# A change to a kernel

A Trainium2 kernel in raw Bass. Each change is traced through the code before it is run; then its result is given, and at the end why.

## The inputs

From the reference program:

~~~python
D_MODEL = 1024
BATCH = 1
SEQ = 256
DEPTH = 1
D_MIX = D_MODEL
ATTN_HEAD_DIM = 64
ATTN_HEADS = (D_MIX // 2) // ATTN_HEAD_DIM
ATTN_KV_HEADS = 2
ATTN_WIDTH = ATTN_HEADS * ATTN_HEAD_DIM
ATTN_KV_WIDTH = ATTN_KV_HEADS * ATTN_HEAD_DIM
WINDOW = 128
BLOCK = 128
ROPE_THETA = 10000.0
GLA_HEADS = 4
GLA_WIDTH = D_MIX - ATTN_WIDTH
GLA_DV = GLA_WIDTH // GLA_HEADS
GLA_DK = GLA_DV // 2
GLA_QK_WIDTH = GLA_HEADS * GLA_DK
GLA_GATE_RANK = 16
GLA_GATE_TAU = 16.0
GLA_CHUNK = 64
D_FF = 2816
PLE_DIM = 256
EPS = 1e-6
IN_SIZES = (ATTN_WIDTH, ATTN_KV_WIDTH, ATTN_KV_WIDTH,
            GLA_QK_WIDTH, GLA_QK_WIDTH, GLA_WIDTH, GLA_GATE_RANK, GLA_WIDTH)
D_IN = sum(IN_SIZES)
DEPTH_2 = 2
N_AB_LAYERS = (DEPTH_2 + 1) // 2
N_C_LAYERS = DEPTH_2 // 2
M_HEADS = 4
M_QK_DIM = 64
M_V_DIM = 128
M_CHUNK = 64
GATE_SOFTCAP = 15.0
G_HEADS = 4
G_K_DIM = 128
G_V_DIM = 128
G_CHUNK = 64
SHORT_CONV = 4
C_HEADS = 8
C_K_DIM = D_MODEL // C_HEADS
C_V_DIM = D_MODEL // C_HEADS
C_CHUNK = 32
def setup_inputs(seed=0):
    out = dict(first_inputs(seed))
    for name, value in second_inputs(seed + 1).items():
        if name != "x":
            out[name + "_2"] = value
    return out
def setup_inputs(seed=0):
    import zlib
    import numpy as np
    out = dict(_drawn_inputs(seed))
    spreads = {}
    factors = {'q_norm': 6.104,
     'k_norm': 5.215,
     'attn_sinks': 31.34,
     'ple_gate_norm': 3.801,
     'ffn_conv_b_2': 2.739}
    for name, (base, spread) in spreads.items():
        noise = np.random.default_rng([zlib.crc32(name.encode()), seed]).standard_normal(out[name].shape)
        drawn = base * np.exp(spread * noise) if base else spread * noise
        out[name] = __import__('jax').numpy.asarray(drawn.astype(out[name].dtype))
    for name, factor in factors.items():
        out[name] = (out[name] * factor).astype(out[name].dtype)
    return out
~~~

## The kernel

This version passes the check below. Parts that the changes do not touch are left out, as marked.

~~~python
from contextlib import ExitStack
import numpy as np
import concourse.bass as bass
from concourse import mybir
F32 = mybir.dt.float32
F32R = mybir.dt.float32r
U32 = mybir.dt.uint32
ALU = mybir.AluOpType
ACT = mybir.ActivationFunctionType
AX_X = mybir.AxisListType.X
P = 128
SEQ = 256
NT = SEQ // P
D = 1024
KC = D // P
# ... lines 16 to 19 left out
BANK = 512
# ... lines 21 to 62 left out
    def after(self, name):
        if self.numbered is None:
            return self.sem("pe_done"), 1
        s, n = self.numbered[name]
        return self.sem(s), n
def build(nc, A, out, numbered, stop=None):
    const_at, _ = shape_constants()
    ctx = ExitStack()
    with ctx:
        steps = Steps(nc, ctx, numbered)
        after = steps.after
        def sb(name, shape, dt=F32):
            return ctx.enter_context(nc.sbuf_tensor(name, shape, dt))
        def sem(name):
            return ctx.enter_context(nc.semaphore(name))
# ... lines 78 to 80 left out
        xh = sb("xh", [P, KC, SEQ], F32R)
        xl = sb("xl", [P, KC, SEQ], F32R)
# ... lines 83 to 87 left out
        small = sb("small", [P, 1792])
        zero_r = sb("zero_r", [P, P], F32R)
        arena = sb("arena", [P, 13824])
        psum = ctx.enter_context(nc.psum_tensor("psum", [P, 8, BANK], F32))
# ... lines 92 to 100 left out
        def bank(b, a=0, n=BANK):
            return psum[:, b, a:a + n]
# ... lines 103 to 108 left out
        nrm = arena[:, 11776:13824].rearrange("p (t d) -> p t d", t=NT)
# ... lines 110 to 114 left out
        lo_done = sem("lo_done")
        used = sem("used")
# ... lines 117 to 141 left out
        def pool_gain(pool, name):
# ... lines 143 to 146 left out
            for v in GAINS[n][1]:
                pool.dma_start(gain[:, n % 2, at:at + v.shape[0]], v.partition_broadcast(P)).then_inc(gains_in[n % 2], 16)
# ... lines 149 to 161 left out
        first_slot, total_slots = {}, 0
        for part, slots in PARTS:
            first_slot[part] = total_slots
            total_slots += slots
        def sp_slot(sp, s, i, shape, parts):
            if not (isinstance(i, int) and s + RING * i < RING):
                sp.wait_ge(lo_done, 2 * (s - RING) + 2 + 2 * RING * i)
# ... lines 169 to 198 left out
        def split_hi(act, p, shape=(4, 512), i=0):
            if p % 2 == 0:
                act.wait_ge(loaded[(p // 2) % RING], 32 * (p // 2 // RING + 1) + 32 * i)
            if not (isinstance(i, int) and p + 2 * RING * i < RING):
                act.wait_ge(used, p - RING + 1 + 2 * RING * i)
            r, hi, _ = piece_of(p, shape)
            nc.scalar.activation(hi, r, ACT.Copy).then_inc(hi_done, 1)
        def split_lo(dve, p, shape=(4, 512), i=0):
            dve.wait_ge(hi_done, p + 1 + 2 * RING * i)
            r, hi, lo = piece_of(p, shape)
            nc.vector.tensor_tensor(lo, r, hi.bitcast(F32), ALU.subtract).then_inc(lo_done, 1)
        def weights(p, a, b):
            return (whi[:, p % RING, 0:a * b].rearrange("p (a b) -> p a b", a=a),
                    wlo[:, p % RING, 0:a * b].rearrange("p (a b) -> p a b", a=a))
        def three(pe_out, sh, sl, mh, ml, start, stop):
            nc.tensor.matmul(pe_out, sh, mh, start=start, stop=False, skip_group_check=True)
            nc.tensor.matmul(pe_out, sh, ml, start=False, stop=False, skip_group_check=True)
            return nc.tensor.matmul(pe_out, sl, mh, start=False, stop=stop, skip_group_check=True)
        def pe_turn(pe, X, t, b, to, tile, ready):
            pe.wait_ge(*after(ready))
            for c in range(4):
                last = nc.tensor.transpose(bank(to, c * P, P), tile[:, t, b * BANK + c * P:b * BANK + c * P + P], ident)
            last.then_inc(*steps.did("pe", f"{X}.T{t}{b}"))
        def turned(t, b, at):
            return (bank(at).rearrange("p (c t) -> p c t", c=4),
                    xh[:, 4 * b:4 * b + 4, t * P:t * P + P], xl[:, 4 * b:4 * b + 4, t * P:t * P + P])
        def act_turn(act, X, t, b, at):
            src, hi, _ = turned(t, b, at)
            act.wait_ge(*after(f"{X}.T{t}{b}"))
            nc.scalar.activation(hi, src, ACT.Copy).then_inc(*steps.did("act", f"{X}.xh{t}{b}"))
        def dve_turn(dve, X, t, b, at):
            src, hi, lo = turned(t, b, at)
            dve.wait_ge(*after(f"{X}.xh{t}{b}"))
            nc.vector.tensor_tensor(lo, src, hi.bitcast(F32), ALU.subtract).then_inc(*steps.did("dve", f"{X}.xl{t}{b}"))
        half_power = few.take(64)
        junk, junk2 = few.take(1), few.take(1)
        def pool_rstd(pool, name, total, n, count, scratch):
            nc.gpsimd.tensor_scalar(scratch, total, 1.0 / count, EPS, ALU.mult, ALU.add)\
                .then_inc(*steps.did("pool", f"{name}.mean"))
            pool.wait_ge(*after(f"{name}.mean"))
# ... lines 239 to 241 left out
        POST = {"abo": "abp", "ffn2": "ffn2p", "hgo": "hgp", "ffn3": "ffn3p"}
        BANKS = [(t, b) for t in range(NT) for b in range(2)]
        sums = {}
        def row_sums(X):
            if X not in sums:
                sums[X] = (few.take(4), few.take(NT), few.take(NT))
            return sums[X]
        def cut(tile, t, b):
            return tile[:, t, b * BANK:b * BANK + BANK]
        def product_ready(prev, t, b):
            if (t, b) == (1, 1):
                return used, 2 * (first_slot[prev] + dict(PARTS)[prev])
            return after(f"{prev}.acc{t}{b}")
        def act_squares(act, src, total, t, b, done):
# ... lines 256 to 270 stand in the diff
                for b in range(2):
                    wait_h(act, prev, t, b)
                    act_squares(act, cut(h, t, b), total, t, b, f"{X}.ss{t}{b}")
            def scale(t, b):
                act.wait_ge(*after(f"{X}.r{t}"))
                act.wait_ge(*after(f"{X}.w{t}{b}"))
# ... lines 277 to 287 stand in the diff
                act_turn(act, X, 1, b, 2 + b)
        def wait_h(eng, prev, t, b):
            if prev == "x":
                if b == 0:
                    eng.wait_ge(x_in[t], 16)
# ... lines 293 to 303 stand in the diff
                        .then_inc(*steps.did("pool", f"{Y_}.{ss}m{t}"))
                    pool.wait_ge(*after(f"{Y_}.{ss}{t}1"))
                    pool.wait_ge(*after(f"{Y_}.{ss}m{t}"))
                    nc.gpsimd.tensor_scalar(m, total[:, 2 * t + 1:2 * t + 2], 1.0 / D, m, ALU.mult, ALU.add)\
                        .then_inc(*steps.did("pool", f"{Y_}.{ss}n{t}"))
                    pool.wait_ge(*after(f"{Y_}.{ss}n{t}"))
                    nc.gpsimd.tensor_tensor(r[:, t:t + 1], m, half_power[:, 0:1], ALU.pow)\
                        .then_inc(*steps.did("pool", f"{Y_}.{'pr' if ss == 'ps' else 'r'}{t}"))
        def dve_between(dve, prev, X):
            def product_gain(t, b):
                g = gain_of(dve, POST[prev])
                dve.wait_ge(*after(f"{prev}.ps{t}{b}"))
                nc.vector.tensor_tensor(cut(nrm, t, b), bank(2 * t + b), g[:, b * BANK:b * BANK + BANK], ALU.mult)\
                    .then_inc(*steps.did("dve", f"{prev}.p{t}{b}"))
            def gated(t, b):
                dve.wait_ge(*after(f"ple.g{t}{b}"))
                nc.vector.tensor_tensor(cut(sgm, t, b), cut(sgm, t, b), cut(emb, t, b), ALU.mult).then_inc(*steps.did("dve", f"ple.m{t}{b}"))
# ... lines 321 to 326 left out
            def add(t):
                for b in range(2):
# ... lines 329 to 336 left out
                    elif prev == "ple":
                        dve.wait_ge(*after(f"ple.m{t}{b}"))
# ... lines 339 to 342 left out
            def gained(t, b):
                g = gain_of(dve, X)
                dve.wait_ge(*after(f"{X}.ss{t}{b}"))
# ... lines 346 to 353 left out
            if prev == "x":
# ... lines 355 to 358 left out
                for t, b in BANKS:
                    dve_turn(dve, X, t, b, 2 * t + b)
                return
            if prev in POST or prev == "ple":
                prepare(1)
# ... lines 364 to 387 stand in the diff
                for n, (hi, lo) in enumerate(parts):
                    if (t, b) == (0, 0):
                        pe.wait_ge(lo_done, p + n + 1)
                    wh, wl = weights(p + n, 1, D)
                    last = three(bank(2 * t + b), hi[:, tok], lo[:, tok], wh[:, 0, col], wl[:, 0, col],
                                 start=(start and n == 0), stop=(n == len(parts) - 1))
                    if (t, b) == (1, 1):
# ... lines 395 to 436 stand in the diff
                    kc = 2 * k + kk
# ... lines 438 to 447 stand in the diff
                pe_piece(pe, p + c, hidh[:, q, c, :], hidl[:, q, c, :], False, i)
        def ffn_loop(eng, body):
            body(0)
            with eng.Fori(1, GROUPS // 2) as i:
# ... lines 452 to 460 stand in the diff
                for half in range(2):
                    q = p + 4 + 6 * half
                    pe_gate_up(pe, n, i * 2 + half + 1, (half + 1) % 2, q, i)
# ... lines 464 to 470 left out
        def act_hidden(act, n, g, q, p, i):
            G0 = n * GROUPS
            first = isinstance(g, int) and g == 0
            act.wait_ge(used, p + 2 * RING * i - (0 if first else 2))
            if n < 2:
                nc.scalar.activation(sg[:, q], psum[:, 4 + 2 * q:6 + 2 * q, 0:256], ACT.Silu).then_inc(sg_ready, 1)
# ... lines 477 to 508 left out
        def act_hid_hi(act, n, g, q, p, i):
            act.wait_ge(hp_ready, g + n * GROUPS + 1)
            if not (isinstance(g, int) and g < 2):
                act.wait_ge(used, p - 6 + 2 * RING * i)
# ... lines 513 to 539 left out
        def dve_ffn(dve, n, following):
# ... lines 541 to 557 left out
            first_pieces(split_lo, dve, following, (0, 1))
            dve_hid_lo(dve, n, g, 0)
            if n == 1:
                dve_turn_p(dve)
# ... lines 562 to 567 stand in the diff
                    first, shape = (2 * first_slot["emb"], (2, D)) if st == "ple" else (2 * first_slot["ab"], (8, 16))
                    split(eng, first + k, shape if k < 2 else (4, 512) if st == "ab" else (2, D))
                else:
                    split(eng, 2 * first_slot[st] + k)
        ALL = slice(None)
# ... lines 573 to 606 left out
        def piece_at(part, u):
            return 2 * (first_slot[part] + 2 * u)
# ... lines 609 to 616 left out
        eT = arena[:, 0:3072].rearrange("p (s k n) -> p s k n", s=3, k=8)
        a_ss, a_r = few.take(20), few.take(20)
# ... lines 619 to 628 stand in the diff
            pe_unit(pe, piece_at(X, 2), columns=[(0, bank(5, 0, 256), True), (128, bank(5, 256, 256), False)],
                    rows=[(256, 272, [bank(6, 0, 16), bank(6, 16, 16)], (True, False))], shape=(4, 272))
        def act_a_rows(act):
            act.wait_ge(used, piece_at("mix0", 2))
            sq = sqa.rearrange("p (t n) -> p t n", t=NT)
            nc.scalar.activation(sq[:, :, 0:512], psum[:, 0:2, :], ACT.Square).then_inc(*steps.did("act", "a.sq"))
            nc.scalar.activation(sq[:, :, 512:640], psum[:, 2:4, 0:128], ACT.Square).then_inc(*steps.did("act", "a.sk"))
            nc.scalar.activation(av, psum[:, 2:4, 128:256], ACT.Copy).then_inc(*steps.did("act", "a.v"))
        def pool_a(pool):
            pool.wait_ge(*after("a.ss"))
            pool_rstd(pool, "a.r", a_ss, 20, 64, a_r)
        def dve_a_sums(dve):
            sq = sqa.rearrange("p (t n) -> p t n", t=NT)
            ss = a_ss.rearrange("p (t k) -> p t k", t=NT)
            dve.wait_ge(*after("a.sk"))
            nc.vector.tensor_reduce(ss, sq.rearrange("p t (k d) -> p t k d", d=64), AX_X, ALU.add)\
                .then_inc(*steps.did("dve", "a.ss"))
        def dve_a_rows(dve):
# ... lines 647 to 663 left out
            for name, n, out_, heads in (("k", kn, kr, 2), ("q", qn, qr, 8)):
# ... lines 665 to 668 left out
                lo, hi = slice(0, 32), slice(32, 64)
                dve.wait_ge(*after(f"a.{name}g"))
                nc.vector.tensor_tensor(o[:, :, :, lo], v[:, :, :, lo], c, ALU.mult).then_inc(*steps.did("dve", f"a.{name}1"))
                nc.vector.tensor_tensor(o[:, :, :, hi], v[:, :, :, hi], c, ALU.mult).then_inc(*steps.did("dve", f"a.{name}2"))
                if name == "q":
                    dve.wait_ge(*after("a.kr"))
                nc.vector.tensor_tensor(t_, v[:, :, :, hi], s, ALU.mult).then_inc(*steps.did("dve", f"a.{name}3"))
                dve.wait_ge(*after(f"a.{name}3"))
                nc.vector.tensor_tensor(o[:, :, :, lo], o[:, :, :, lo], t_, ALU.subtract).then_inc(*steps.did("dve", f"a.{name}4"))
                dve.wait_ge(*after(f"a.{name}4"))
                nc.vector.tensor_tensor(t_, v[:, :, :, lo], s, ALU.mult).then_inc(*steps.did("dve", f"a.{name}5"))
                dve.wait_ge(*after(f"a.{name}5"))
                nc.vector.tensor_tensor(o[:, :, :, hi], o[:, :, :, hi], t_, ALU.add).then_inc(*steps.did("dve", f"a.{name}r"))
# ... lines 682 to 697 left out
        def act_a_turned(act):
            act.wait_ge(*after("a.T"))
            nc.scalar.activation(rows(qT), psum[:, 0:2, :], ACT.Copy).then_inc(*steps.did("act", "a.qT"))
# ... lines 701 to 704 left out
        def pe_a_scores(pe):
            for name in ("a.qT", "a.kT", "g.q", "g.k", "g.glr"):
                pe.wait_ge(*after(name))
            for par in range(2):
                part = slice(64 * par, 64 * par + 64)
# ... lines 710 to 852 left out
        def dve_g_sum(dve):
# ... lines 854 to 856 left out
            for c in range(2):
                part = slice(c * 256, c * 256 + 256)
# ... lines 859 to 872 left out
        def dve_level_l(dve, X, n, half, q, k, e, l, ready=()):
# ... lines 874 to 887 left out
        def pe_g_levels(pe):
            for t in range(NT):
                pe_turn(pe, "mix0o", t, 0, t, mix, "a.mix1")
            for n in range(len(ALL_LEVELS) + 1):
# ... lines 892 to 902 left out
                for par in range(2):
                    part = slice(64 * par, 64 * par + 64)
                    for c in range(2):
# ... lines 906 to 909 left out
                        for t in range(NT):
                            tok = slice(c * 256 + t * P, c * 256 + t * P + P)
# ... lines 912 to 916 left out
        def dve_g_put(dve, n):
            dve.wait_ge(*after(f"g.P{n}"))
            if n == 0:
                nc.vector.tensor_copy(g_cross, psum[:, 4:6, 0:256]).then_inc(*steps.did("dve", "g.put0"))
# ... lines 921 to 931 left out
        def dve_g_levels(dve):
            for n, half in enumerate(ALL_LEVELS):
                ready = ["g.b", "g.q"] if n == 0 else [f"g.l{n - 1}"]
# ... lines 935 to 953 left out
        def act_g_gate(act):
            act.wait_ge(used, piece_at("mix0o", 0))
# ... lines 956 to 975 left out
        def dve_g_out(dve):
# ... lines 977 to 987 left out
            for t in range(NT):
                nc.vector.tensor_tensor(mix[:, t, 512:1024], osq[:, t * 512:t * 512 + 512], sil[:, t, :], ALU.mult)\
                    .then_inc(*steps.did("dve", f"mix0o.n{t}"))
# ... lines 991 to 1021 left out
        def act_mix0(act):
# ... lines 1023 to 1039 left out
            out_splits(split_hi, act, "mix0o", (4, 5))
            act_heads(act, "g", psum[:, 4:6, :], osq.rearrange("p (t n) -> p t n", t=NT), "g.O")
            out_splits(split_hi, act, "mix0o", (6,))
# ... lines 1043 to 1049 stand in the diff
            dve_params(dve)
            split4(split_lo, dve, M(1), which=(2, 3))
            split4(split_lo, dve, M(2), (4, 272))
            dve_a_sums(dve)
            split4(split_lo, dve, M(3), which=(0, 1))
# ... lines 1055 to 1067 left out
            out_splits(split_lo, dve, "mix0o", (4, 5))
            dve_g_out(dve)
# ... lines 1070 to 1076 stand in the diff
                    last = nc.tensor.transpose(bank(6, c * 256 + t * P, P), p_rows[:, t, c * P:c * P + P], ident)
            last.then_inc(*steps.did("pe", "emb.T"))
        def act_turn_p(act):
            act.wait_ge(*after("emb.T"))
            act.wait_ge(used, 2 * (first_slot["emb"] - 1))
            nc.scalar.activation(hidh[:, 1], bank(6).rearrange("p (c t) -> p c t", c=2), ACT.Copy).then_inc(*steps.did("act", "emb.xh"))
        def dve_turn_p(dve):
            dve.wait_ge(*after("emb.xh"))
            nc.vector.tensor_tensor(hidl[:, 1], bank(6).rearrange("p (c t) -> p c t", c=2), hidh[:, 1].bitcast(F32), ALU.subtract)\
                .then_inc(*steps.did("dve", "emb.xl"))
        def pe_ple(pe):
            pe.wait_ge(*after("emb.xl"))
            p = 2 * first_slot["emb"]
            for c in range(2):
                pe.wait_ge(lo_done, p + c + 1)
                wh, wl = weights(p + c, 1, D)
                for t, b in BANKS:
                    tok, col = slice(t * P, t * P + P), slice(b * BANK, b * BANK + BANK)
# ... lines 1095 to 1104 stand in the diff
        def act_ple(act):
            total = emb_sums[0]
            act.wait_ge(used, 2 * first_slot["ple"])
# ... lines 1108 to 1116 stand in the diff
            for t in range(NT):
                pool.wait_ge(*after(f"emb.ss{t}"))
                pool_rstd(pool, f"emb.r{t}", total[:, t:t + 1], 1, D, r[:, t:t + 1])
# ... lines 1120 to 1132 stand in the diff
        Y = {"dk": arena[:, 0:1024], "dq": arena[:, 1024:2048], "dv": arena[:, 2048:3072], "mqk": arena[:, 8192:9216]}
        krow, qrow, vb = arena[:, 3072:4096], arena[:, 4096:5120], arena[:, 5120:6144]
# ... lines 1135 to 1148 left out
        def spread_heads(a, t=None):
            return a.rearrange("p (t k) -> p t k", k=4).unsqueeze(3).broadcast_to([P, a.shape[1] // 4, 4, P])
        def conv_banks(name):
            return {"mqk": (0, 1), "dk": (0, 1), "dq": (6, 7), "dv": (0, 1)}[name]
        def conv_tap(name, k, c):
            if name == "mqk":
# ... lines 1155 to 1165 stand in the diff
            for c in range(4):
                last = nc.scalar.activation(Y[name][:, c * 256:c * 256 + 256], bank(b[c // 2], (c % 2) * 256, 256), ACT.Identity,
# ... lines 1168 to 1178 left out
                last.then_inc(*steps.did("dve", f"{name}.c{k}"))
        def act_conv_silu(act, name):
# ... lines 1181 to 1199 stand in the diff
            z, src = by_t(gz), bank(7, 0, 32).rearrange("p (t n) -> p t n", t=NT)
            b = spread["ab_m_gate_bias_2"].unsqueeze(1).broadcast_to([P, NT, 8])
# ... lines 1202 to 1233 left out
        def pe_gate_sums(pe):
# ... lines 1235 to 1250 left out
            pe.wait_ge(*after("gate.col"))
# ... lines 1252 to 1256 left out
        def dve_gate_rows(dve):
            dve.wait_ge(*after("gate.cum"))
            nc.vector.tensor_copy(gcum, bank(7, 0, 16)).then_inc(*steps.did("dve", "gate.col"))
            dve.wait_ge(*after("gate.col"))
# ... lines 1261 to 1295 left out
        def dve_m_v(dve):
            dve.wait_ge(used, ab_p["mv"] + 4)
# ... lines 1298 to 1301 left out
        def pe_m_scores(pe):
# ... lines 1303 to 1305 left out
            for par in range(2):
                part = slice(64 * par, 64 * par + 64)
# ... lines 1308 to 1347 left out
        def dve_m_norm(dve):
            dve.wait_ge(*after("m.sq"))
            nc.vector.tensor_reduce(m_ss, m_sq.rearrange("p (k d) -> p k d", d=P), AX_X, ALU.add).then_inc(*steps.did("dve", "m.ss"))
# ... lines 1351 to 1409 left out
        def dve_delta_matrices(dve):
            dve.wait_ge(*after("dE"))
            for name, b, dst in (("dNT", 2, dNT), ("dat", 4, dat)):
                dve.wait_ge(*after(f"{name}.p"))
                nc.vector.tensor_tensor(by_t(dst), psum[:, b:b + 2, :], by_t(dE), ALU.mult).then_inc(*steps.did("dve", name))
# ... lines 1415 to 1434 left out
        def act_delta_start(act):
            for name, dst, b in (("dN", dN, 0), ("dX", dX, 2)):
                act.wait_ge(*after(f"{name}.T"))
                nc.scalar.activation(by_t(dst), psum[:, b:b + 2, :], ACT.Copy).then_inc(*steps.did("act", name))
# ... lines 1439 to 1503 left out
        def dve_delta_out(dve):
# ... lines 1505 to 1528 left out
            nc.vector.tensor_reduce(d_ss, d_sq.rearrange("p (k d) -> p k d", d=P), AX_X, ALU.add).then_inc(*steps.did("dve", "d.ss"))
# ... lines 1530 to 1534 left out
            dve.wait_ge(*after("ab.last"))
            for t in range(NT):
                nc.vector.tensor_tensor(mix[:, t, 512:1024], mix[:, t, 512:1024], gtmp[:, t * 512:t * 512 + 512], ALU.mult)\
                    .then_inc(*steps.did("dve", f"abo.n{t}"))
        def pe_ab(pe):
# ... lines 1540 to 1548 left out
            pe.wait_ge(*after("dq.c0"))
# ... lines 1550 to 1569 left out
        def pe_turn_after(pe):
            for k in range(4):
                if k == 0:
                    pe.wait_ge(*after("d.o1"))
                pe_out(pe, "abo", k)
            for t in range(NT):
                pe_turn(pe, "abo", t, 1, 6 + t, mix, f"abo.n{t}")
# ... lines 1577 to 1585 stand in the diff
            S("dk", (0,))
            act_conv_silu(act, "mqk")
# ... lines 1588 to 1606 left out
            act.wait_ge(*after("m.ss"))
            act.wait_ge(*after("m.n"))
            act.wait_ge(used, ab_p["mo"] + 4)
            act.wait_ge(*after("dk.ss"))
            nc.scalar.activation(by_t(arena[:, 9216:10240]), psum[:, 6:8, :], ACT.Sigmoid).then_inc(*steps.did("act", "m.sig"))
            nc.scalar.activation(dE, dE0, ACT.Copy).then_inc(*steps.did("act", "dE"))
            S("dg", (0, 1, 2))
            for name, dst, b in (("kT2", kT2, 4), ("kbT", kbT, 2), ("qT2", qT2, 6)):
                act.wait_ge(*after(f"{name}.T"))
                nc.scalar.activation(rows(dst), psum[:, b:b + 2, :], ACT.Copy).then_inc(*steps.did("act", name))
# ... lines 1617 to 1619 left out
            act.wait_ge(used, ab_p["dg"] + 4)
            act.wait_ge(*after("dat"))
            nc.scalar.activation(by_t(gtmp), psum[:, 6:8, :], ACT.Silu).then_inc(*steps.did("act", "d.gate"))
# ... lines 1623 to 1627 left out
            nc.scalar.activation(by_t(d_sq), mix[:, :, 512:1024], ACT.Square).then_inc(*steps.did("act", "d.osq"))
            out_splits(split_hi, act, "abo", (5,))
# ... lines 1630 to 1642 stand in the diff
            dve_m_v(dve)
            dve_gate_rows(dve)
# ... lines 1645 to 1677 left out
            for n in range(len(SOLVE)):
                dve_delta_level(dve, n)
                if n in (3, 4):
                    out_splits(split_lo, dve, "abo", (n - 3,))
            for t in range(NT):
                dve_turn(dve, "abo", t, 0, 6 + t)
            dve_delta_out(dve)
# ... lines 1685 to 1691 stand in the diff
            pool_delta(pool)
            next_gain(pool, gains)
        HW = 4 * SEQ
# ... lines 1695 to 1703 left out
        hu = lambda n: piece_at("hg", n)
# ... lines 1705 to 1726 left out
        def act_h_forget(act, u):
            act.wait_ge(used, hu(u) + 4)
# ... lines 1729 to 1755 left out
        def act_h_q(act, u):
            act.wait_ge(used, hu(2 + u) + 4)
            nc.scalar.activation(hq[u], wide2(4 + 2 * u), ACT.Silu).then_inc(*steps.did("act", f"hq{u}"))
        def act_h_v(act, u):
            act.wait_ge(used, hu(4 + u) + 4)
            act.wait_ge(*after("hg.T11"))
            nc.scalar.activation(mix[:, :, 512 * u:512 * u + 512], psum[:, 4 + 2 * u:6 + 2 * u, :], ACT.Copy, scale=float(P) ** -0.5)\
                .then_inc(*steps.did("act", f"hv{u}"))
        def act_h_gate(act, u):
            act.wait_ge(used, hu(6 + u) + 4)
# ... lines 1766 to 1773 stand in the diff
            X = f"h{u}"
            if n >= 2:
                pe.wait_ge(*after(f"{X}.put{n - 2}"))
            elif u == 1:
# ... lines 1778 to 1807 left out
        def dve_h_levels(dve, u, pieces):
            X = f"h{u}"
            for n, half in enumerate(ALL_LEVELS):
                if n == 0:
                    ready = [f"hb{u}", f"hq{u}", f"hk{u}", "hb1", "hk1"] if u == 0 else ["h0.l7", "hq1"]
                else:
                    ready = [f"{X}.l{n - 1}"]
# ... lines 1815 to 1836 left out
        def act_h_square(act, u):
            act.wait_ge(*after(f"h{u}.O"))
            nc.scalar.activation(by_t(h_sq[u]), psum[:, 6:8, :], ACT.Square).then_inc(*steps.did("act", f"ho{u}.sq"))
        def pool_h(pool, u):
            pool.wait_ge(*after(f"ho{u}.ss"))
            pool_rstd(pool, f"ho{u}.r", h_ss[u], 8, P, h_r[u])
        def dve_h_sums(dve, u):
            dve.wait_ge(*after(f"ho{u}.sq"))
            nc.vector.tensor_reduce(h_ss[u], h_sq[u].rearrange("p (k d) -> p k d", d=P), AX_X, ALU.add).then_inc(*steps.did("dve", f"ho{u}.ss"))
# ... lines 1846 to 1850 left out
        def dve_h_out_gate(dve, u):
            m = mix[:, :, 512 * u:512 * u + 512]
            dve.wait_ge(*after(f"ho{u}.n"))
# ... lines 1854 to 1862 stand in the diff
            pe.wait_ge(*after("hq0"))
            for n in range(4):
# ... lines 1865 to 1892 left out
        def act_hg(act):
# ... lines 1894 to 1925 left out
            for t in range(NT):
                act_turn(act, "hgo", t, 0, 4 + t)
            out_splits(split_hi, act, "hgo", (0, 1))
            act_h_square(act, 1)
            out_splits(split_hi, act, "hgo", (2, 3, 4, 5))
# ... lines 1931 to 1937 stand in the diff
            dve_bounds(dve)
            S(1, (1, 2, 3))
# ... lines 1940 to 1969 left out
            out_splits(split_lo, dve, "hgo", (2, 3))
            dve_h_out_norm(dve, 1)
            dve_h_out_gate(dve, 1)
            out_splits(split_lo, dve, "hgo", (4, 5))
# ... lines 1974 to 1980 stand in the diff
            pool.wait_ge(*after("h0.O"))
            nc.gpsimd.memset(h_at, 0.0).then_inc(*steps.did("pool", "h1.at0"))
            pool_h(pool, 0)
            g = gain_of(pool, "hgh")
            for u in range(2):
                a = by_t(h_sil[u])
                pool.wait_ge(*after(f"hs{u}"))
                nc.gpsimd.tensor_tensor(a, a, g[:, 512 * u:512 * u + 512].unsqueeze(1).broadcast_to([P, NT, 512]), ALU.mult)\
                    .then_inc(*steps.did("pool", "hg.last" if u else "hs0.g"))
# ... lines 1990 to 2045 left out
        STAGES = ["ffn0", "mix0", "ffn1", "ple", "ab", "ffn2", "hg", "ffn3"]
# ... lines 2047 to 2053 stand in the diff
        def _(sp):
            for st in stages:
                if st.startswith("ffn"):
# ... lines 2057 to 2069 left out
        def _(pool):
# ... lines 2071 to 2074 left out
            for prev, st in steps_of:
# ... lines 2076 to 2091 left out
                if st == "ab":
                    pool_ab(pool, gains)
                if st == "hg":
                    pool_hg(pool, gains)
# ... lines 2096 to 2106 stand in the diff
                    act_mix0(act)
                if st == "ple":
                    act_ple(act)
                if st == "ab":
                    act_ab(act)
                if st == "hg":
                    act_hg(act)
        @block.vector
# ... lines 2115 to 2125 stand in the diff
                    dve_mix0(dve)
                if st == "ple":
                    dve_ple(dve)
                if st == "ab":
# ... lines 2130 to 2165 left out
~~~

## The check

Each version is built for the chip and then run in the instruction-level simulator with its race detector on. The run must end, and the outputs must be finite and agree with the reference within bounds. A version can fail by a data race, a semaphore race, a deadlock, NaN or inf, wrong values, a read of memory that it has not written, or a refusal by the build. The simulator fills memory that was never written with NaN and refuses most reads of bytes that still belong to an earlier tile.

## Change 1, to the kernel above

~~~diff
--- before.py
+++ after.py
@@ -256,15 +256,18 @@
             nc.scalar.activation(cut(nrm, t, b), src, ACT.Square, accum_out=total[:, 2 * t + b:2 * t + b + 1])\
                 .then_inc(*steps.did("act", done))
         def act_between(act, prev, X):
-            if prev in POST:
-                for t, b in BANKS:
+            def product_squares(t, b):
+                if prev in POST:
                     act.wait_ge(*product_ready(prev, t, b))
                     act_squares(act, bank(2 * t + b), row_sums(prev)[0], t, b, f"{prev}.ps{t}{b}")
+            for t, b in BANKS[:3]:
+                product_squares(t, b)
             if prev == "ple":
                 for t, b in BANKS:
                     act.wait_ge(*product_ready(prev, t, b))
                     nc.scalar.activation(cut(sgm, t, b), bank(2 * t + b), ACT.Sigmoid).then_inc(*steps.did("act", f"ple.g{t}{b}"))
             if X is None:
+                product_squares(1, 1)
                 return
             total, _, r = row_sums(X)
             def squares(t):
@@ -277,11 +280,18 @@
                 nc.scalar.activation(cut(nrm, t, b), cut(nrm, t, b), ACT.Identity, scale=r[:, t:t + 1])\
                     .then_inc(*steps.did("act", f"{X}.n{t}{b}"))
             squares(0)
+            product_squares(1, 1)
             scale(0, 0)
             scale(0, 1)
-            squares(1)
-            act_turn(act, X, 0, 0, 0)
-            act_turn(act, X, 0, 1, 1)
+            if prev in POST:
+                act_turn(act, X, 0, 0, 0)
+                act_turn(act, X, 0, 1, 1)
+                squares(1)
+            else:
+                squares(1)
+                act_turn(act, X, 0, 0, 0)
+                act_turn(act, X, 0, 1, 1)
+            more_pieces(split_hi, act, X)
             for b in range(2):
                 scale(1, b)
             for b in range(2):
@@ -293,11 +303,11 @@
             else:
                 eng.wait_ge(*after(f"{prev}.h{t}{b}"))
         def pool_between(pool, prev, X):
-            for Y_, ss in ((prev, "ps"), (X, "ss")):
-                if (ss == "ps" and prev not in POST) or Y_ is None:
-                    continue
-                total, mean, r = row_sums(Y_)
-                for t in range(NT):
+            for t in range(NT):
+                for Y_, ss in ((prev, "ps"), (X, "ss")):
+                    if (ss == "ps" and prev not in POST) or Y_ is None:
+                        continue
+                    total, mean, r = row_sums(Y_)
                     m = mean[:, t:t + 1]
                     pool.wait_ge(*after(f"{Y_}.{ss}{t}0"))
                     nc.gpsimd.tensor_scalar(m, total[:, 2 * t:2 * t + 1], 1.0 / D, EPS, ALU.mult, ALU.add)\
@@ -364,24 +374,42 @@
             gained(0, 0)
             gained(0, 1)
             add(1)
+            dve_turn(dve, X, 0, 0, 0)
+            dve_turn(dve, X, 0, 1, 1)
             gained(1, 0)
             gained(1, 1)
-            dve_turn(dve, X, 0, 0, 0)
-            dve_turn(dve, X, 0, 1, 1)
+            more_pieces(split_lo, dve, X)
             dve_turn(dve, X, 1, 0, 2)
             dve_turn(dve, X, 1, 1, 3)
-        def pe_between(pe, X):
-            for t, b in BANKS:
-                pe_turn(pe, X, t, b, 2 * t + b, nrm, f"{X}.n{t}{b}")
+        def pe_between(pe, X, piece):
+            def halves_turned(t, k):
+                if X.startswith("ffn"):
+                    if k % 2 == 0:
+                        pe.wait_ge(*after(f"{X}.xl{t}{k // 2}"))
+                elif k == 0:
+                    pe.wait_ge(*after(f"{X}.xl{t}1"))
+            for b in range(2):
+                pe_turn(pe, X, 0, b, b, nrm, f"{X}.n0{b}")
+            for k in range(4):
+                if k == 3:
+                    for b in range(2):
+                        pe_turn(pe, X, 1, b, 2 + b, nrm, f"{X}.n1{b}")
+                halves_turned(0, k)
+                piece(0, k)
+            for k in range(4):
+                halves_turned(1, k)
+                piece(1, k)
         def wait_turned(pe, X, b):
             pe.wait_ge(*after(f"{X}.xl1{b}"))
-        def pe_piece(pe, p, hi, lo, start, i=0):
+        def pe_piece(pe, p, hi, lo, start, i=0, tile=None):
             pe.wait_ge(lo_done, p + 1 + 2 * RING * i)
             wh, wl = weights(p, 1, D)
             for t, b in BANKS:
-                tok, col = slice(t * P, t * P + P), slice(b * BANK, b * BANK + BANK)
-                last = three(bank(2 * t + b), hi[:, tok], lo[:, tok], wh[:, 0, col], wl[:, 0, col], start=start, stop=False)
-            last.then_inc(used, 1)
+                if tile in (None, t):
+                    tok, col = slice(t * P, t * P + P), slice(b * BANK, b * BANK + BANK)
+                    last = three(bank(2 * t + b), hi[:, tok], lo[:, tok], wh[:, 0, col], wl[:, 0, col], start=start, stop=False)
+            if tile != 0:
+                last.then_inc(used, 1)
         def pe_last_pieces(pe, X, p, parts, start=False):
             for t, b in BANKS:
                 tok, col = slice(t * P, t * P + P), slice(b * BANK, b * BANK + BANK)
@@ -395,42 +423,43 @@
                         last.then_inc(used, 1)
                 if (t, b) != (1, 1):
                     last.then_inc(*steps.did("pe", f"{X}.acc{t}{b}"))
-        def pe_out(pe, part, k):
-            if k == 0:
+        def pe_out(pe, part, k, tile=None):
+            if k == 0 and tile is None:
                 wait_turned(pe, part, 0)
-            pe_piece(pe, 2 * first_slot[part] + k, xh[:, k, :], xl[:, k, :], k == 0)
+            pe_piece(pe, 2 * first_slot[part] + k, xh[:, k, :], xl[:, k, :], k == 0, tile=tile)
         def pe_out_last(pe, part):
             wait_turned(pe, part, 1)
-            pe_last_pieces(pe, part, 2 * first_slot[part] + 4, [(xh[:, k, :], xl[:, k, :]) for k in range(4, 8)])
-        def pe_unit(pe, p, rows=(), columns=(), shape=(4, 512), which=(0, 1, 2, 3), turned=None):
+            for k in (4, 5):
+                pe_out(pe, part, k)
+            pe_last_pieces(pe, part, 2 * first_slot[part] + 6, [(xh[:, k, :], xl[:, k, :]) for k in (6, 7)])
+        def pe_unit(pe, p, rows=(), columns=(), shape=(4, 512), which=(0, 1, 2, 3), tile=None):
             for k in which:
-                if turned and k % 2 == 0:
-                    wait_turned(pe, turned, k // 2)
                 pe.wait_ge(lo_done, p + k + 1)
                 wh, wl = weights(p + k, shape[0] // 2, shape[1])
                 for kk in range(2):
                     kc = 2 * k + kk
                     for c0, c1, outs, starts in rows:
-                        for t in range(NT):
+                        for t in range(NT) if tile is None else (tile,):
                             tok = slice(t * P, t * P + P)
                             last = three(outs[t], xh[:, kc, tok], xl[:, kc, tok], wh[:, kk, c0:c1], wl[:, kk, c0:c1],
                                          start=(kc == 0 and starts[t]), stop=(kc == KC - 1))
+                    tok = slice(0, SEQ) if tile is None else slice(tile * P, tile * P + P)
                     for c0, o, starts in columns:
-                        last = three(o, wh[:, kk, c0:c0 + P], wl[:, kk, c0:c0 + P], xh[:, kc, :], xl[:, kc, :],
-                                     start=(kc == 0 and starts), stop=(kc == KC - 1))
-                last.then_inc(used, 1)
+                        last = three(o[:, tok], wh[:, kk, c0:c0 + P], wl[:, kk, c0:c0 + P], xh[:, kc, tok], xl[:, kc, tok],
+                                     start=(kc == 0 and starts and tile != 1), stop=(kc == KC - 1))
+                if tile != 0:
+                    last.then_inc(used, 1)
         def out_splits(split, eng, part, which):
             for k in which:
                 split(eng, 2 * first_slot[part] + k, (2, D))
         def split4(fn, eng, p, shape=(4, 512), which=(0, 1, 2, 3)):
             for k in which:
                 fn(eng, p + k, shape)
-        def pe_gate_up(pe, n, g, q, p, i):
+        def pe_gate_up(pe, n, g, q, p, i, which=(0, 1, 2, 3), tile=None):
             if not isinstance(g, int) or n * GROUPS + g >= 2:
                 pe.wait_ge(hid_lo, g + n * GROUPS - 1)
-            for k in range(4):
-                if isinstance(g, int) and g == 0 and k % 2 == 0:
-                    wait_turned(pe, f"ffn{n}", k // 2)
+            a, z = (0, SEQ) if tile is None else (tile * P, tile * P + P)
+            for k in which:
                 pe.wait_ge(lo_done, p + k + 1 + 2 * RING * i)
                 wh, wl = weights(p + k, 2, 512)
                 for kk in range(2):
@@ -438,10 +467,11 @@
                     for c in range(2):
                         for j in range(2):
                             col = slice(256 * j + 128 * c, 256 * j + 128 * c + 128)
-                            last = three(psum[:, 4 + 2 * q + c, 256 * j:256 * j + 256], wh[:, kk, col],
-                                         wl[:, kk, col], xh[:, kc, :], xl[:, kc, :],
-                                         start=(kc == 0 and j == 0), stop=(kc == KC - 1))
-                last.then_inc(used, 1)
+                            last = three(psum[:, 4 + 2 * q + c, 256 * j + a:256 * j + z], wh[:, kk, col],
+                                         wl[:, kk, col], xh[:, kc, a:z], xl[:, kc, a:z],
+                                         start=(kc == 0 and j == 0 and tile != 1), stop=(kc == KC - 1))
+                if tile != 0:
+                    last.then_inc(used, 1)
         def pe_down(pe, n, g, q, p, i):
             pe.wait_ge(hid_lo, g + n * GROUPS + 1)
             for c in range(2):
@@ -452,9 +482,8 @@
                 body(i)
         def pe_ffn(pe, n):
             X = f"ffn{n}"
-            pe_between(pe, X)
             p = 2 * first_slot[X]
-            pe_gate_up(pe, n, 0, 0, p, 0)
+            pe_between(pe, X, lambda t, k: pe_gate_up(pe, n, 0, 0, p, 0, which=(k,), tile=t))
             for b in range(4):
                 nc.tensor.matmul(bank(b), zero_r[:, :], xh[:, 0:2, :], start=True, stop=True, skip_group_check=True)
             def body(i):
@@ -562,6 +591,9 @@
             first_pieces(split_lo, dve, following, (2, 3))
         def rows(a):
             return a.rearrange("p (b n) -> p b n", b=2)
+        def more_pieces(split, eng, st):
+            if st in ("ple", "ab"):
+                first_pieces(split, eng, st, (4, 5))
         def first_pieces(split, eng, st, which):
             for k in which if st in stages else ():
                 if st in ("ple", "ab"):
@@ -619,10 +651,9 @@
         a_max, a_neg, a_den, a_exs = few.take(16), few.take(16), few.take(16), few.take(16)
         def pe_a_proj(pe):
             X = "mix0"
-            pe_between(pe, X)
-            wait_turned(pe, X, 1)
+            pe_between(pe, X, lambda t, k: pe_unit(pe, piece_at(X, 0), rows=[(0, 512, [bank(0), bank(1)], (True, True))],
+                                                   which=(k,), tile=t))
             pe_params(pe)
-            pe_unit(pe, piece_at(X, 0), rows=[(0, 512, [bank(0), bank(1)], (True, True))])
             pe.wait_ge(*after("params"))
             pe_unit(pe, piece_at(X, 1), rows=[(0, 256, [bank(2, 0, 256), bank(3, 0, 256)], (True, True))],
                     columns=[(256, bank(4, 0, 256), True), (384, bank(4, 256, 256), False)])
@@ -1043,7 +1074,7 @@
             for t in range(NT):
                 act_turn(act, "mix0o", t, 1, 6 + t)
             out_splits(split_hi, act, "mix0o", (7,))
-            first_pieces(split_hi, act, "ffn1", (0, 1))
+            first_pieces(split_hi, act, "ffn1", (0, 1, 2, 3))
         def dve_mix0(dve):
             M = lambda u: piece_at("mix0", u)
             split4(split_lo, dve, M(1), which=(0, 1))
@@ -1070,7 +1101,7 @@
             for t in range(NT):
                 dve_turn(dve, "mix0o", t, 1, 6 + t)
             out_splits(split_lo, dve, "mix0o", (7,))
-            first_pieces(split_lo, dve, "ffn1", (0, 1))
+            first_pieces(split_lo, dve, "ffn1", (0, 1, 2, 3))
         def pe_turn_p(pe):
             for c in range(2):
                 for t in range(NT):
@@ -1095,10 +1126,7 @@
                     last = three(bank(4 + 2 * t + b), hidh[:, 1, c, tok], hidl[:, 1, c, tok], wh[:, 0, col], wl[:, 0, col],
                                  start=(c == 0), stop=(c == 1))
                 last.then_inc(used, 1)
-            pe_between(pe, "ple")
-            wait_turned(pe, "ple", 1)
-            for k in range(4):
-                pe_out(pe, "ple", k)
+            pe_between(pe, "ple", lambda t, k: pe_out(pe, "ple", k, tile=t))
             pe_out_last(pe, "ple")
         def made(t):
             return psum[:, 4 + 2 * t:6 + 2 * t, :]
@@ -1108,9 +1136,9 @@
             for t in range(NT):
                 nc.scalar.activation(rows(sgm[:, t, :]), made(t), ACT.Square, accum_out=total[:, t:t + 1])\
                     .then_inc(*steps.did("act", f"emb.ss{t}"))
-            out_splits(split_hi, act, "ple", range(2, 8))
+            out_splits(split_hi, act, "ple", range(4, 8))
             act.wait_ge(*after("emb.ss1"))
-            first_pieces(split_hi, act, "ab", (0, 1))
+            first_pieces(split_hi, act, "ab", (0, 1, 2, 3))
         emb_sums = few.take(NT), few.take(NT)
         def pool_ple(pool):
             total, r = emb_sums
@@ -1120,13 +1148,12 @@
         def dve_ple(dve):
             _, r = emb_sums
             g = gain_of(dve, "emb")
-            out_splits(split_lo, dve, "ple", (2, 3))
             for t in range(NT):
                 dve.wait_ge(*after(f"emb.r{t}"))
                 nc.vector.scalar_tensor_tensor(rows(emb[:, t, :]), made(t), r[:, t:t + 1], rows(g), ALU.mult, ALU.mult)\
                     .then_inc(*steps.did("dve", f"emb.e{t}"))
             out_splits(split_lo, dve, "ple", (4, 5, 6, 7))
-            first_pieces(split_lo, dve, "ab", (0, 1))
+            first_pieces(split_lo, dve, "ab", (0, 1, 2, 3))
         ab_p = {"small": 2 * first_slot["ab"]}
         for n, name in enumerate(("mqk", "mv", "dk", "dq", "dv", "mo", "dg")):
             ab_p[name] = ab_p["small"] + 2 + 4 * n
@@ -1155,11 +1182,12 @@
                 return conv_m[:, k * 4 + c:k * 4 + c + 1]
             c += {"dq": 0, "dk": 4, "dv": 8}[name]
             return conv_g[:, k * 12 + c:k * 12 + c + 1]
-        def pe_conv_unit(pe, name, ready=()):
+        def pe_conv_unit(pe, name, ready=(), which=(0, 1, 2, 3), tile=None):
             for r in ready:
                 pe.wait_ge(*after(r))
             b = conv_banks(name)
-            pe_unit(pe, ab_p[name], columns=[(c * P, bank(b[c // 2], (c % 2) * 256, 256), c % 2 == 0) for c in range(4)])
+            pe_unit(pe, ab_p[name], columns=[(c * P, bank(b[c // 2], (c % 2) * 256, 256), c % 2 == 0) for c in range(4)],
+                    which=which, tile=tile)
         def act_conv_first(act, name):
             act.wait_ge(used, ab_p[name] + 4)
             b = conv_banks(name)
@@ -1181,19 +1209,22 @@
             act.wait_ge(*after(f"{name}.c0"))
             nc.scalar.activation(Y[name], Y[name], ACT.Silu).then_inc(*steps.did("act", f"{name}.y"))
         def pe_ab_first(pe):
-            pe_between(pe, "ab")
-            wait_turned(pe, "ab", 1)
-            for k in range(2):
-                pe.wait_ge(lo_done, ab_p["small"] + k + 1)
-                wh, wl = weights(ab_p["small"] + k, 4, 16)
-                for kk in range(4):
-                    kc = 4 * k + kk
-                    for t in range(NT):
-                        tok = slice(t * P, t * P + P)
-                        last = three(bank(7, t * 16, 16), xh[:, kc, tok], xl[:, kc, tok], wh[:, kk, :], wl[:, kk, :],
-                                     start=(kc == 0 and t == 0), stop=(kc == KC - 1))
-                last.then_inc(used, 1)
-            pe_conv_unit(pe, "mqk")
+            def piece(t, k):
+                if k == 0:
+                    for m in range(2):
+                        if m == 1:
+                            pe.wait_ge(*after(f"ab.xl{t}1"))
+                        pe.wait_ge(lo_done, ab_p["small"] + m + 1)
+                        wh, wl = weights(ab_p["small"] + m, 4, 16)
+                        for kk in range(4):
+                            kc = 4 * m + kk
+                            tok = slice(t * P, t * P + P)
+                            last = three(bank(7, t * 16, 16), xh[:, kc, tok], xl[:, kc, tok], wh[:, kk, :], wl[:, kk, :],
+                                         start=(kc == 0 and t == 0), stop=(kc == KC - 1))
+                        if t == 1:
+                            last.then_inc(used, 1)
+                pe_conv_unit(pe, "mqk", which=(k,), tile=t)
+            pe_between(pe, "ab", piece)
             pe_unit(pe, ab_p["mv"], rows=[(0, 512, [bank(2), bank(3)], (True, True))])
         def dve_gates(dve):
             dve.wait_ge(used, ab_p["small"] + 2)
@@ -1577,9 +1608,7 @@
             pe_out_last(pe, "abo")
         def act_ab(act):
             S = lambda name, which=(0, 1, 2, 3): split4(split_hi, act, ab_p[name], which=which)
-            S("mqk", (2,))
             act_gates(act)
-            S("mqk", (3,))
             S("mv", (0, 1, 2))
             act_conv_first(act, "mqk")
             S("mv", (3,))
@@ -1630,13 +1659,11 @@
             for t in range(NT):
                 act_turn(act, "abo", t, 1, 6 + t)
             out_splits(split_hi, act, "abo", (6, 7))
-            first_pieces(split_hi, act, "ffn2", (0, 1))
+            first_pieces(split_hi, act, "ffn2", (0, 1, 2, 3))
         def dve_ab(dve):
             S = lambda name, which=(0, 1, 2, 3): split4(split_lo, dve, ab_p[name], which=which)
-            S("mqk", (2,))
             dve_gates(dve)
             dve_gate_logs(dve)
-            S("mqk", (3,))
             S("mv", (0, 1, 2))
             dve_conv_rest(dve, "mqk")
             S("mv", (3,))
@@ -1685,7 +1712,7 @@
             for t in range(NT):
                 dve_turn(dve, "abo", t, 1, 6 + t)
             out_splits(split_lo, dve, "abo", (6, 7))
-            first_pieces(split_lo, dve, "ffn2", (0, 1))
+            first_pieces(split_lo, dve, "ffn2", (0, 1, 2, 3))
         def pool_ab(pool, gains):
             next_gain(pool, gains)
             pool_ab_masks(pool)
@@ -1766,8 +1793,9 @@
             if u == 1:
                 act.wait_ge(*after("h0.P8"))
             nc.scalar.activation(by_t(h_sil[u]), psum[:, 4:6, :], ACT.Silu).then_inc(*steps.did("act", f"hs{u}"))
-        def pe_h_columns(pe, n, b):
-            pe_unit(pe, hu(n), columns=[(c * P, bank(b + c // 2, (c % 2) * 256, 256), c % 2 == 0) for c in range(4)])
+        def pe_h_columns(pe, n, b, which=(0, 1, 2, 3), tile=None):
+            pe_unit(pe, hu(n), columns=[(c * P, bank(b + c // 2, (c % 2) * 256, 256), c % 2 == 0) for c in range(4)],
+                    which=which, tile=tile)
         def pe_h_piece(pe, n, k, b):
             pe_unit(pe, hu(n), rows=[(0, 512, [bank(b), bank(b + 1)], (True, True))], which=(k,))
         def pe_h_level(pe, u, n):
@@ -1854,9 +1882,7 @@
             dve.wait_ge(*after("hg.last" if u else "hs0.g"))
             nc.vector.tensor_tensor(m, m, by_t(h_sil[u]), ALU.mult).then_inc(*steps.did("dve", f"hgo.m{u}"))
         def pe_hg(pe):
-            pe_between(pe, "hg")
-            wait_turned(pe, "hg", 1)
-            pe_h_columns(pe, 0, 0)
+            pe_between(pe, "hg", lambda t, k: pe_h_columns(pe, 0, 0, which=(k,), tile=t))
             pe_h_columns(pe, 1, 2)
             pe_h_columns(pe, 2, 4)
             pe_h_columns(pe, 3, 6)
@@ -1931,7 +1957,7 @@
             for t in range(NT):
                 act_turn(act, "hgo", t, 1, 4 + t)
             out_splits(split_hi, act, "hgo", (6, 7))
-            first_pieces(split_hi, act, "ffn3", (0, 1))
+            first_pieces(split_hi, act, "ffn3", (0, 1, 2, 3))
         def dve_hg(dve):
             S = lambda n, which=(0, 1, 2, 3): split4(split_lo, dve, hu(n), which=which)
             S(1, (0,))
@@ -1974,7 +2000,7 @@
             for t in range(NT):
                 dve_turn(dve, "hgo", t, 1, 4 + t)
             out_splits(split_lo, dve, "hgo", (6, 7))
-            first_pieces(split_lo, dve, "ffn3", (0, 1))
+            first_pieces(split_lo, dve, "ffn3", (0, 1, 2, 3))
         def pool_hg(pool, gains):
             pool.wait_ge(*after("hd1.ln"))
             nc.gpsimd.memset(h_at, 0.0).then_inc(*steps.did("pool", "h0.at0"))
@@ -2047,7 +2073,6 @@
         stages = STAGES[:STAGES.index(stop) + 1] if stop else STAGES
         ENDS = dict(zip(STAGES, ["ffn0", "mix0o", "ffn1", "ple", "abo", "ffn2", "hgo", "ffn3"]))
         steps_of = list(zip(["x"] + [ENDS[st] for st in stages], stages + [None]))
-        LATE = ("x", "mix0o", "ple", "abo", "hgo")
         following = dict(zip(stages, stages[1:] + [None]))
         block = ctx.enter_context(nc.Block())
         @block.sync
@@ -2096,11 +2121,9 @@
         @block.scalar
         def _(act):
             act_loads(act)
-            first_pieces(split_hi, act, "ffn0", (0, 1))
+            first_pieces(split_hi, act, "ffn0", (0, 1, 2, 3))
             for prev, st in steps_of:
                 act_between(act, prev, st)
-                if prev in LATE:
-                    first_pieces(split_hi, act, st, (2, 3))
                 if st and st.startswith("ffn"):
                     act_ffn(act, int(st[3]), following[st])
                 if st == "mix0":
@@ -2115,11 +2138,9 @@
         def _(dve):
             nc.vector.memset(zero_r[:, :].bitcast(F32), 0.0).then_inc(*steps.did("dve", "zero_r"))
             nc.vector.memset(ones, 1.0).then_inc(*steps.did("dve", "ones"))
-            first_pieces(split_lo, dve, "ffn0", (0, 1))
+            first_pieces(split_lo, dve, "ffn0", (0, 1, 2, 3))
             for prev, st in steps_of:
                 dve_between(dve, prev, st)
-                if prev in LATE:
-                    first_pieces(split_lo, dve, st, (2, 3))
                 if st and st.startswith("ffn"):
                     dve_ffn(dve, int(st[3]), following[st])
                 if st == "mix0":
~~~

### Trace

1. The hunks in order.
   - `act_between`: only three product squares come first and (1,1) follows `squares(0)`. With a post-norm, `act_turn` of tile 0 moves ahead of `squares(1)`. `more_pieces` is added.
   - `pool_between`: the token tile becomes the outer loop.
   - `dve_between`: the tile 0 `dve_turn` calls move ahead of `gained(1,*)`, and `more_pieces` follows.
   - `pe_between`: takes a `piece` callback and runs pieces 0..3 on tile 0, then on tile 1. Tile 1 is transposed into banks 2,3 at k=3.
   - `pe_piece`, `pe_out`, `pe_unit`, `pe_gate_up`: a `tile` argument; `used` is not incremented for tile 0.
   - `pe_out_last`: pieces 4,5 run singly, 6,7 in the last group.
   - `pe_ffn`, `pe_a_proj`, `pe_ple`, `pe_ab_first`, `pe_hg`: use the callback. `pe_params` moves after unit 0.
   - Split lists: four pieces ahead instead of two; `LATE` goes; `ple` 2,3 and `mqk` 2,3 move to `more_pieces`.

2. Can moving `product_squares(1, 1)` close a cycle? For abo→ffn2, ACT does ps00, ps01, ps10, then `squares(0)`, which waits for h00 and h01. Those come from `add(0)` on DVE. In the printed order `prepare(1)` stands directly before `gained(0, 0)`, and `gained(0, 0)` needs ss00, hence h00. So `add(0)` must precede `prepare(1)`, or the starting version would already have hung. `prepare`'s own body is left out; from its name and place it takes tile 1's products. Then ps11 follows `squares(0)` on ACT, `prepare(1)` meets it, and `gained(0,0)` supplies w00 to `scale(0,0)`. The chain is acyclic.

3. Pool order under that: t=0 waits ps00, ps01, gives pr0, waits ss00, ss01, gives r0. Then t=1 waits ps10, ps11. The old order would have waited for ps11 before ss0; neither needs the other through Pool. With X None, ACT still issues (1,1) before its return, and Pool's `Y_ is None` continues. Nothing sticks.

4. DVE against ACT for tile 0: `add(1)`, `dve_turn(0,*)`, `gained(1,*)`. With a post-norm ACT does `act_turn(0,*)` and then `squares(1)`; xl00 needs xh00, which needs T00, which needs n00. No step of `squares(1)` or `gained(1,*)` is needed. Without one, `squares(1)` comes first and waits h1b from `add(1)`, which DVE issues before its turns. Both resolve. On the x path DVE turns all four at the end; tile 0 pieces then merely start late.

5. Does the ring hold the extra pieces? Each loop trip advances 12 pieces (`q = p + 4 + 6 * half`) and is written `2 * RING * i`, so RING is 6. `split_hi` for piece p waits `used` ≥ p-5. The widest case is ab: tile 0 needs two small pieces and mqk 0..3, six in all, before any `used` of the stage. With base B, piece B+5 waits `used` ≥ B, every earlier piece consumed, which holds after ple ends. Six slots for six pieces: it fits exactly.

6. Order for that case: ACT's `more_pieces` (B+4, B+5) stands before `scale(1,*)`, and DVE's before `dve_turn(1,*)`. PE needs B+4 at mqk k=2, before it transposes tile 1 at k=3. ACT reaches B+4 after T00 and T01 only; DVE after `gained(1,*)`, whose ss1b ACT has already issued. PE does not hold either up.

7. Four pieces ahead at a stage's end: with next base B, B+3 waits `used` ≥ B-2. The old `pe_out_last` released 4..7 together near the end; the new one counts 4 and 5 singly and reaches B-2 by itself. Pieces 4,5 need lo splits and xl1b, all issued earlier on ACT and DVE (turns and 6,7, then the next stage). Holds for mix0o, ple, abo and hgo.

8. Piece numbering: ple starts at emb, so 0,1 are emb, 2,3 are ple 0,1, and `more_pieces` 4,5 are ple 2,3; `act_ple` resumes at `range(4, 8)`, DVE at 4. For ab, 4,5 are mqk 2,3 with shape (4,512), and the removed `S("mqk", ...)` lines match. No piece is split twice or skipped, so the `hi_done` and `lo_done` counts stay aligned.

9. `used`: tile 1 increments once per k. In `pe_ab_first` the `if t == 1` lies inside the loop over m, giving B+1, B+2, then B+3..B+6. `dve_gates` waits B+2, when both tiles' sums in bank 7 are complete. Counts agree.

10. Accumulation bits. The Trainium skill's PSUM page states that a `first_mm` matmul clears the bits of its whole 2 KiB bank, and a later matmul overwrites where the bit is clear. Gate/up bank 4: tile 0, j=0, kc=0 starts; j=1 writes columns 256..383 without start; tile 1 writes 128..255 and 384..511, all with start False, onto clear bits. No tile 1 start wipes tile 0's sums. Columns are alike: c even starts on tile 0 only. In the rows called per tile and in `pe_out` each tile has its own bank, so `start` at k=0 is right for both. Bank 7: start only for t=0, tile 1 columns 16..31 still clear.

11. Banks against readers. Tile 0 turns use 0,1; non-ffn pieces wait xl01 before writing 0 or 1, and xl01 follows xh01, so both readers are done. Tile 1 turns use 2,3, free because n1b follows h1b. ple's tile 1 products in 2,3 wait xl11. ab's early bank 7 write follows xl01, which lies after emb.e1 in DVE order, and emb.e1 depends on ss1. The ffn zero matmuls into 0..3 follow xl10 and xl11. No collision.

12. Operand data: ffn k=0,1 use kc 0..3 (xl00), k=2,3 use kc 4..7 (xl01), as `halves_turned` waits. ACT and DVE write tile 1 columns 128..255 of `xh`/`xl` while PE reads 0..127: disjoint bytes. The slices `o[:, tok]` are 128 columns of a 256 view, or all 256; legal.

13. `pe_params` moved: its body is left out. Unit 0 waits for nothing of params, and the wait stands before unit 1, so in the old order banks 0,1 could not safely hold params. M(0) is split during ffn0 and DVE's M(1) 0,1 need only `used` ≥ base, so no new wait arises.

14. Weighing: no fault found. The riskiest new access is tile 1's startless accumulation and its bank reuse; `start=(kc == 0 and j == 0 and tile != 1)` and the xl waits close it. The tightest wait is the six-piece ab ring, which fits. Unseen lines leave a residue. The forecast is a pass.

Verdict before the run: it passes the check (chance of passing: 86 in 100).

### Result

The version passed the check.

## Why change 1 passed

A near version failed with a data race:

~~~text
PsumBankConflict: PSUM bank conflict (core 0): PE WRITE(psum) and the earlier Activation READ(psum) both use PSUM bank 1, partitions 0-31, and nothing orders them: the earlier instruction is Activation instruction #302 and engine PE is only synchronized with Activation instructions through #301.
Prior Instruction I-1558 : ACT Activation wait:S[pe_done]>=50 out=[dt.float32r@xh_set+1024:[[2048, 128], [256, 4], [1, 128]]] in=[dt.float32@psum_set+512:[[4096, 128], [1, 512]], 0, 1, 0] func=ActivationFunctionType.Copy  update:S[act_done]++1
[cut]
~~~

From that version to this one (the hunks that bear on the fault; 6 others are left out):

~~~diff
--- before.py
+++ after.py
@@ -378,7 +379,14 @@
             gained(1, 0)
             gained(1, 1)
+            more_pieces(split_lo, dve, X)
             dve_turn(dve, X, 1, 0, 2)
             dve_turn(dve, X, 1, 1, 3)
         def pe_between(pe, X, piece):
+            def halves_turned(t, k):
+                if X.startswith("ffn"):
+                    if k % 2 == 0:
+                        pe.wait_ge(*after(f"{X}.xl{t}{k // 2}"))
+                elif k == 0:
+                    pe.wait_ge(*after(f"{X}.xl{t}1"))
             for b in range(2):
                 pe_turn(pe, X, 0, b, b, nrm, f"{X}.n0{b}")
@@ -387,10 +395,8 @@
                     for b in range(2):
                         pe_turn(pe, X, 1, b, 2 + b, nrm, f"{X}.n1{b}")
-                if k % 2 == 0:
-                    pe.wait_ge(*after(f"{X}.xl0{k // 2}"))
+                halves_turned(0, k)
                 piece(0, k)
             for k in range(4):
-                if k % 2 == 0:
-                    wait_turned(pe, X, k // 2)
+                halves_turned(1, k)
                 piece(1, k)
         def wait_turned(pe, X, b):
~~~

The change lets PE start a stage's first products on tile 0 before tile 1 is turned. The easiest place to break is banks 0 and 1: `pe_turn` puts tile 0's two transposes there, ACT's `act_turn` and DVE's `dve_turn` read them, and the first products of `ple`, `ab`, `hg` and `mix0` write there.

For those stages `halves_turned` waits at k == 0 for `{X}.xl{t}1`. DVE's step xl01 reads bank 1 after waiting for xh01, and follows xl00 on the queue, so all four reads precede the first product. Only ffn stages wait by halves, because their gate-up products go to banks from `4 + 2 * q + c`.

The near version waited `{X}.xl0{k // 2}` for every stage, so at k=0 only xl00 was known. Its message shows just that: a PE write to bank 1 against Activation instruction #302, an `ACT.Copy` from `psum_set+512` to `xh_set+1024`, the shape of xh01, with PE synchronized only through #301. The stage is not named; one whose product writes bank 1 at k=0 is likely. The rule comes from the message and the PSUM page: two engines on one bank and quadrant must be ordered.

`more_pieces` supplies the pieces PE needs before tile 1 is turned.

On a chip. No chip run of this version is shown, and a pass in the simulator leaves that open.

The trace in hindsight. The forecast was right. Step 11 decided it: non-ffn pieces wait xl01 before writing banks 0 or 1, which is exactly what the near version lacked. Step 10's bit argument holds: tile 1 never starts a shared bank. Step 5's six pieces against `used` recount correctly for a ring of 6. Step 2 rested on the left-out body of `prepare`, step 13 on that of `pe_params`, and step 5 inferred RING from the loop stride. The pass settles these doubts for the simulator: no deadlock, and no conflict over the params banks.

To carry over. When the first product of a stage is moved ahead of part of a PSUM transpose's evacuation, check for each stage which banks that product writes and that PE waits for the last reader of each, not only for the operand half it consumes.
